# A change to a kernel

A Trainium2 kernel in Tile. Each change is traced through the code before it is run; then its result is given, and at the end why.

## The inputs

From the reference program:

~~~python
D_MODEL = 1024
BATCH = 1
SEQ = 512
DEPTH = 2
CTX_LEN = 256
GRID_W = 64
EPS = 1e-6
ROPE_BASE = 10000.0
Q_BLOCK = 128
f32 = jnp.float32
H_A = 4
DH_A = 64
DV_A = 2 * DH_A
A_W = H_A * DV_A
H_B = 4
DH_B = 128
B_W = H_B * DH_B
GDN_CHUNK = 64
CONV_K = 5
H_C = 8
DH_C = 128
WIN_R = 8
WIN_C = 16
MIX_ODD = H_C * DH_C
MIX_EVEN = A_W + B_W
EVEN_IN = 3 * A_W + 4 * B_W + 4 * H_B
EVEN_CUTS = [A_W, 2 * A_W, 3 * A_W, 3 * A_W + 3 * B_W, 3 * A_W + 4 * B_W]
FF_HIDDEN = ((8 * D_MODEL // 3 + 255) // 256) * 256
N_EVEN = (DEPTH + 1) // 2
N_ODD = DEPTH // 2
kernel_name = "hybrid_diffattn_gdn_natten_trunk"
_drawn_inputs = setup_inputs
def setup_inputs(seed: int = 0) -> dict:
    key = jax.random.key(seed)
    ks = jax.random.split(key, 24)
    d = D_MODEL
    nrm = lambda k, shape, s: jax.random.normal(k, shape, f32) * s
    dt = jnp.exp(jax.random.uniform(ks[17], (N_EVEN, 2, H_B), f32, math.log(1e-3), math.log(1e-1)))
    return {
        "x": nrm(ks[0], (BATCH, SEQ, d), 1.0),
        "c": nrm(ks[1], (BATCH, d), 1.0),
        "ctx": nrm(ks[2], (BATCH, CTX_LEN, d), 1.0),
        "c_ctx": nrm(ks[3], (d,), 1.0),
        "ada_w": nrm(ks[4], (DEPTH, d, 6 * d), 0.5 * d ** -0.5),
        "ada_b": nrm(ks[5], (DEPTH, 6 * d), 0.01),
        "norm_mix": 1.0 + nrm(ks[6], (DEPTH, d), 0.02),
        "norm_ffn": 1.0 + nrm(ks[7], (DEPTH, d), 0.02),
        "ffn_w_in": nrm(ks[8], (DEPTH, d, 2 * FF_HIDDEN), d ** -0.5),
        "ffn_w_out": nrm(ks[9], (DEPTH, FF_HIDDEN, d), FF_HIDDEN ** -0.5),
        "even_w_in": nrm(ks[10], (N_EVEN, d, EVEN_IN), d ** -0.5),
        "even_w_out": nrm(ks[11], (N_EVEN, MIX_EVEN, d), MIX_EVEN ** -0.5),
        "diff_qk_gain": 1.0 + nrm(ks[12], (N_EVEN, 2, DH_A), 0.02),
        "diff_lambda": nrm(ks[13], (N_EVEN, 4, DH_A), 0.1),
        "diff_subln": 1.0 + nrm(ks[14], (N_EVEN, DV_A), 0.02),
        "gdn_conv": nrm(ks[15], (N_EVEN, CONV_K, 3 * B_W), CONV_K ** -0.5),
        "gdn_a_log": jnp.log(jax.random.uniform(ks[16], (N_EVEN, 2, H_B), f32, 1.0, 16.0)),
        "gdn_dt_bias": dt + jnp.log(-jnp.expm1(-dt)),
        "gdn_norm": 1.0 + nrm(ks[18], (N_EVEN, DH_B), 0.02),
        "odd_w_in": nrm(ks[19], (N_ODD, d, 3 * MIX_ODD), d ** -0.5),
        "odd_w_out": nrm(ks[20], (N_ODD, MIX_ODD, d), MIX_ODD ** -0.5),
        "na_qk_gain": 1.0 + nrm(ks[21], (N_ODD, 2, DH_C), 0.02),
        "na_rpb": nrm(ks[22], (N_ODD, H_C, 2 * WIN_R - 1, 2 * WIN_C - 1), 0.02),
    }
def setup_inputs(seed=0):
    import zlib
    import numpy as np
    out = dict(_drawn_inputs(seed))
    spreads = {}
    factors = {'ada_b': 3.51,
     'norm_mix': 8.0,
     'norm_ffn': 6.656,
     'diff_qk_gain': 8.0,
     'diff_lambda': 8.0,
     'diff_subln': 58.067,
     'gdn_norm': 8.0,
     'na_qk_gain': 8.0,
     'na_rpb': 200.0}
    for name, (base, spread) in spreads.items():
        noise = np.random.default_rng([zlib.crc32(name.encode()), seed]).standard_normal(out[name].shape)
        drawn = base * np.exp(spread * noise) if base else spread * noise
        out[name] = __import__('jax').numpy.asarray(drawn.astype(out[name].dtype))
    for name, factor in factors.items():
        out[name] = (out[name] * factor).astype(out[name].dtype)
    return out
~~~

## The kernel

This version passes the check below. Parts that the changes do not touch are left out, as marked.

~~~python
import math
from contextlib import ExitStack
import concourse.bass as bass
import concourse.tile as tile
from concourse import mybir
F32 = mybir.dt.float32
F32R = mybir.dt.float32r
I32 = mybir.dt.int32
AF = mybir.ActivationFunctionType
ALU = mybir.AluOpType
AX = mybir.AxisListType
PSUM = bass.MemoryType.PSUM
D = 1024
NC_TOK = 256
NL_TOK = 512
NT = NC_TOK + NL_TOK
KT = 8
EPS = 1e-6
HID_T = 22
GROUPS = [(0, 6), (6, 5), (11, 6), (17, 5)]
CTX = slice(0, 256)
LAT = slice(256, 768)
# ... lines 23 to 26 left out
def const_layout():
# ... lines 28 to 40 left out
    for b in (16, 32, 64):
        c = np.arange(64)
        colf = 2 * b * (c // b) + c % b
        rp, rb = p // (2 * b), (p // b) % 2
# ... lines 45 to 54 left out
    return np.concatenate(parts, axis=1)
# ... lines 56 to 59 left out
def lab(name):
    LAB[0] = name
    MARK(name)
class Weave:
    SPAN = 30000
    def __init__(self, tc):
        self.tc = tc
        self.base = tc.cur_priority
        self.pc = {}
        self.t = 0.0
        self.s = []
        self.done = set()
    def add(self, gen, prio, name=None, after=(), cls=0):
# ... lines 73 to 97 left out
def build(tc, a, out, dbg=None):
    nc = tc.nc
    V, G, S, T, DMA = nc.vector, nc.gpsimd, nc.scalar, nc.tensor, nc.sync
    es = ExitStack()
    with es:
        cp = es.enter_context(tc.tile_pool(name="cp", bufs=1))
        hp = es.enter_context(tc.tile_pool(name="hp", bufs=1))
        wp = es.enter_context(tc.tile_pool(name="wp", bufs=4))
        def ct(name, shape, dt=F32):
            return cp.tile(shape, dt, name=name, tag=name)
        cst = ct("cst", [128, CONST.shape[1]])
        DMA.dma_start(out=cst, in_=a["cst"])
# ... lines 110 to 112 left out
        ident, ones = cc("ident"), cc("le")[:, 127:128]
# ... lines 114 to 121 left out
            st = wp.tile([128, n], F32, name="st", tag="st", bufs=2)
# ... lines 123 to 125 left out
        def wsplit(src, n):
            st = wstage(src, n)
            hi = wp.tile([128, n], F32R, name="whi", tag="whi", bufs=3)
            lo = wp.tile([128, n], F32R, name="wlo", tag="wlo", bufs=3)
            S.activation(out=hi, in_=st, func=AF.Copy)
            V.tensor_tensor(out=lo, in0=st, in1=hi.bitcast(F32), op=ALU.subtract)
            return hi, lo
        nops = []
        dep = mybir.DependencyInfo(mybir.DependencyClass.Sync, mybir.DependencyReason.DATA)
        def mm3(ps, pairs, pace=0):
            n = 3 * len(pairs)
            c = 0
            for wh, wl, xh, xl in pairs:
                for p, q in ((wh, xh), (wh, xl), (wl, xh)):
                    r = T.matmul(out=ps, lhsT=p, rhs=q, start=(c == 0), stop=(c == n - 1))
                    if pace and c % pace == 0 and len(nops) >= 2:
                        tc.add_manual_dep(r.ins, nops[-2].name, dep, reason="pace")
                    if pace and (c % pace == pace - 1 or c == n - 1):
                        g = G.engine_nop()
                        tc.add_manual_dep(g.ins, r.ins.name, dep, reason="pace")
                        nops.append(g.ins)
                    c += 1
        def rsqrt(pool, v, n, tag="rs"):
            y = pool.tile([128, n], F32, name="rs_y", tag=tag + "y")
            t = pool.tile([128, n], F32, name="rs_t", tag=tag + "t")
            vh = pool.tile([128, n], F32, name="rs_v", tag=tag + "v")
            V.tensor_scalar(out=y.bitcast(I32), in0=v.bitcast(I32), scalar1=1, scalar2=None, op0=ALU.logical_shift_right)
            V.tensor_scalar(out=y.bitcast(I32), in0=y.bitcast(I32), scalar1=-1.0, scalar2=float(0x5F375A86), op0=ALU.mult, op1=ALU.add)
            V.tensor_scalar(out=vh, in0=v, scalar1=-0.5, scalar2=None, op0=ALU.mult)
            for _ in range(3):
                V.tensor_tensor(out=t, in0=y, in1=y, op=ALU.mult)
                V.tensor_tensor(out=t, in0=t, in1=vh, op=ALU.mult)
                V.scalar_tensor_tensor(out=y, in0=t, scalar=1.5, in1=y, op0=ALU.add, op1=ALU.mult)
            return y
        scT = ct("scT", [128, KT, 32])
        V.memset(scT, 0.0)
        S.activation(out=scT[:, :, 0:2], in_=cvec, func=AF.Silu)
        scal = {}
# ... lines 164 to 166 left out
        def ada_gen(l, b, psp, mk, stage=None, gap=1200, kg=KT):
            lab(f"ada{l}{b}")
            sc = ct(f"scal{l}{b}", [128, 2, 16])
            for hf in range(2):
                row = cp.tile([128, 256], F32, name="adrow", tag="adrow")
                for k in range(KT):
                    st = (stage or wstage)(a["ada_w"][l, b, hf, k], 1024)
                    if k % kg == 0:
                        acc = psp.tile([128, 256], F32, name="adacc", tag=mk)
                    for j in range(4):
                        T.matmul(
                            out=acc[32 * j:32 * j + 32, :], lhsT=scT[:, k, :], rhs=st[:, 256 * j:256 * j + 256],
                            start=(k % kg == 0), stop=(k % kg == kg - 1), tile_position=(0, 32 * j),
                        )
                    if k == kg - 1:
                        V.tensor_copy(out=row, in_=acc)
                    elif k % kg == kg - 1:
                        V.tensor_tensor(out=row, in0=acc, in1=row, op=ALU.add)
                    yield 450, gap
                tp = psp.tile([128, 2, 128], F32, name="adtp", tag=mk)
                for q in range(2):
                    T.transpose(out=tp[:, q, :], in_=row[:, q * 128:q * 128 + 128], identity=ident)
                for s in range(2):
                    o = 16 * b + 8 * hf
                    V.tensor_tensor(
                        out=sc[:, s, 8 * hf:8 * hf + 8].rearrange("p (j q) -> p j q", q=2),
                        in0=tp.rearrange("p q (j u) -> p j q u", u=32)[:, :, :, s],
                        in1=ada_b[:, l, o:o + 8].rearrange("p (j q) -> p j q", q=2), op=ALU.add,
                    )
            names = [("sh_m", "sc_m"), ("g_m", "sh_f"), ("sc_f", "g_f")][b]
            for i, nm in enumerate(names):
                for s in range(2):
                    v = sc[:, s, 8 * i:8 * i + 8]
                    if nm.startswith("sc"):
                        w = 0 if nm == "sc_m" else 1
                        t = ct(f"gain{l}{w}{s}", [128, KT])
                        V.scalar_tensor_tensor(out=t, in0=v, scalar=1.0, in1=nrm[:, l, w, :], op0=ALU.add, op1=ALU.mult)
                        scal[l, "a_m" if w == 0 else "a_f", s] = t
                    else:
                        scal[l, nm, s] = v
            yield 500, 0
        def new_h(lat_only=False):
            hi = [hp.tile([128, NT], F32R, name=f"hhi{k}", tag=f"hhi{k}") for k in range(KT)]
            lo = [hp.tile([128, NT], F32R, name=f"hlo{k}", tag=f"hlo{k}") for k in range(KT)]
            return hi, lo
        def norm_mod(x, av, sv, pool, psp, mk, lat_only=False, perm=False):
            lab("norm")
            c0 = 256 if lat_only else 0
            tts = list(range(c0 // 128, 6))
            segs = ([] if lat_only else [(1, CTX)]) + [(0, LAT)]
            ssq = pool.tile([128, NT], F32, name="ssq", tag="ssq", bufs=1)
            for k in range(KT):
                sq = ssq if k == 0 else pool.tile([128, NT], F32, name="sq", tag="sq", bufs=2)
                S.activation(out=sq[:, c0:], in_=x[k][:, c0:], func=AF.Square)
                if k:
                    G.tensor_tensor(out=ssq[:, c0:], in0=ssq[:, c0:], in1=sq[:, c0:], op=ALU.add)
            sp = psp.tile([128, 512], F32, name="sp", tag=mk)
            for tt in tts:
                T.matmul(out=sp[:, tt:tt + 1], lhsT=ssq[:, tt * 128:tt * 128 + 128], rhs=ones, start=True, stop=True)
            ms = pool.tile([128, 6], F32, name="ms", tag="ms", bufs=1)
            t0 = tts[0]
            V.tensor_scalar(out=ms[:, t0:], in0=sp[:, t0:6], scalar1=1.0 / D, scalar2=EPS, op0=ALU.mult, op1=ALU.add)
            r = rsqrt(pool, ms[:, t0:], 6 - t0)
            rb = pool.tile([128, NT], F32, name="rb", tag="rb", bufs=1)
            for _, sl in segs:
                bp = psp.tile([128, 512], F32, name="bp", tag=mk)
                n = sl.stop - sl.start
                for i in range(n // 128):
                    c = sl.start // 128 + i - t0
                    T.matmul(out=bp[:, i * 128:i * 128 + 128], lhsT=r[:, c:c + 1].to_broadcast([128, 128]), rhs=ident, start=True, stop=True)
                S.activation(out=rb[:, sl], in_=bp[:, 0:n], func=AF.Copy)
            hi, lo = new_h()
            for k in range(KT):
                t = pool.tile([128, NT], F32, name="nt", tag="nt", bufs=2)
                for s, sl in segs:
                    o, i0, i1 = t[:, sl], x[k][:, sl], rb[:, sl]
                    if perm and s == 0:
                        o = o.rearrange("p (c r) -> p r c", r=8)
                        i0 = i0.rearrange("p (r c) -> p r c", r=8)
                        i1 = i1.rearrange("p (r c) -> p r c", r=8)
                    V.scalar_tensor_tensor(out=o, in0=i0, scalar=av[s][:, k:k + 1], in1=i1, op0=ALU.mult, op1=ALU.mult)
                    S.activation(out=hi[k][:, sl], in_=t[:, sl], func=AF.Identity, bias=sv[s][:, k:k + 1])
                    V.scalar_tensor_tensor(
                        out=lo[k][:, sl], in0=t[:, sl], scalar=sv[s][:, k:k + 1], in1=hi[k][:, sl].bitcast(F32),
# ... lines 251 to 256 stand in the diff
        dr = es.enter_context(tc.tile_pool(name="dr", bufs=1, space=bass.MemoryType.DRAM))
        kx.mixd = [dr.tile([128, NT], F32, name=f"mixd{i}", tag=f"mixd{i}") for i in range(4)]
        kx.mixa = [dr.tile([128, NT], F32, name=f"mixa{i}", tag=f"mixa{i}") for i in range(4)]
        kx.qkvd = [[dr.tile([128, 772], F32, name=f"qkvd{i}{z}", tag=f"qkvd{i}{z}") for z in range(3)] for i in range(4)]
        kx.x1d = [dr.tile([128, NT], F32, name=f"x1d{c}", tag=f"x1d{c}") for c in range(KT)]
        kx.rawd = [dr.tile([128, 6, 256], F32, name=f"rawd{i}", tag=f"rawd{i}") for i in range(6)]
        kx.sgd = [dr.tile([128, NT], F32, name=f"sgd{i}", tag=f"sgd{i}") for i in range(4)]
        with tc.tile_pool(name="x0", bufs=1) as x0p, tc.tile_pool(name="x0s", bufs=2, space=PSUM) as x0s:
            x = []
            for k in range(KT):
                t = x0p.tile([128, NT], F32, name=f"x0_{k}", tag=f"x0_{k}")
                DMA.dma_start(out=t, in_=a["xT"][:, k, :])
                x.append(t)
            def stage0(src, n):
                st = x0p.tile([128, n], F32, name="st0", tag="st0", bufs=12)
                if src is not None:
                    DMA.dma_start(out=st, in_=src)
                return st
            ada_block(0, 0, x0s, "a", stage=stage0)
            hi, lo = norm_mod(
                x, [scal[0, "a_m", 0], scal[0, "a_m", 1]], [scal[0, "sh_m", 0], scal[0, "sh_m", 1]], x0p, x0s, "n"
            )
        if dbg == "h0":
            for k in range(KT):
                t = cp.tile([128, 512], F32, name="dbg", tag="dbg")
                V.tensor_tensor(out=t, in0=hi[k][:, LAT].bitcast(F32), in1=lo[k][:, LAT].bitcast(F32), op=ALU.add)
                DMA.dma_start(out=out[:, k, :], in_=t)
            return
        x = l0_mixer(kx, hi, lo, es)
        if dbg == "x1":
            for k in range(KT):
                DMA.dma_start(out=out[:, k, :], in_=x[k][:, LAT])
            return
        if dbg == "c1":
            for k in range(KT):
# ... lines 292 to 310 stand in the diff
    tc, nc, a = kx.tc, kx.nc, kx.a
    V, G, S, T, DMA = nc.vector, nc.gpsimd, nc.scalar, nc.tensor, nc.sync
    DR = nc.gpsimd
    cc, ident, ones, wsplit, mm3, rsqrt, scal = kx.cc, kx.ident, kx.ones, kx.wsplit, kx.mm3, kx.rsqrt, kx.scal
    es, es2, es3 = ExitStack(), ExitStack(), ExitStack()
    with es:
        dn = es.enter_context(tc.tile_pool(name="dn", bufs=1))
        dp = es.enter_context(tc.tile_pool(name="dp", bufs=2, space=PSUM))
        mp = es2.enter_context(tc.tile_pool(name="mp", bufs=1))
        ma = es3.enter_context(tc.tile_pool(name="ma", bufs=1, side="right"))
        pp = es2.enter_context(tc.tile_pool(name="pp", bufs=2, space=PSUM))
        pq = es2.enter_context(tc.tile_pool(name="pq", bufs=1, space=PSUM))
        sp = es2.enter_context(tc.tile_pool(name="sp", bufs=1, space=PSUM))
        drp = es.enter_context(tc.tile_pool(name="drp", bufs=1, space=bass.MemoryType.DRAM))
        def mt(name, shape, bufs=1, dt=F32, tag=None):
            return mp.tile(shape, dt, name=name, tag=tag or name, bufs=bufs)
        def at(name, shape, bufs=1, dt=F32, tag=None):
            return ma.tile(shape, dt, name=name, tag=tag or name, bufs=bufs)
        def dps(n):
            return dp.tile([128, n], F32, name="d", tag="d")
        def pps(shape):
            return pp.tile(shape, F32, name="m", tag="m")
        def qps(shape):
            return pq.tile(shape, F32, name="p", tag="p")
        def load(name, shape):
            t = mt(name, shape)
            DMA.dma_start(out=t, in_=a[name])
# ... lines 338 to 367 left out
        def vpair(i):
# ... lines 369 to 371 left out
            for k0, k1 in ((0, 3), (3, 6), (6, 8)) if i == 0 else ((0, 4), (4, 8)):
                wh, wl = wsplit(a[f"w0v{i}"][:, k0 * n:k1 * n], (k1 - k0) * n)
# ... lines 374 to 386 left out
        def fm_unit(src, evict):
            wh, wl = wsplit(src, 1024)
# ... lines 389 to 579 left out
        def b_inv(h, d):
# ... lines 581 to 583 left out
            for b in (16, 32, 64):
                msk = cc(("yf" if d == 0 else "yb") + str(b))
                xsel = X.rearrange("p c (P two b) -> p (c P) two b", two=2, b=b)[:, :, d, :]
                np_ = 64 // b
# ... lines 588 to 614 left out
        def b_scan(h, d):
# ... lines 616 to 649 left out
            for stp, c in enumerate(order):
                u = mt("u", [128, 128], bufs=2)
                up = pps([128, 2, 128])
# ... lines 653 to 659 left out
                if stp < 5:
                    kg = mt("kg", [128, 128], bufs=2)
# ... lines 662 to 704 left out
        def a_dense(h):
            lab(f"Ad{h}")
            ws = [wsplit(a["w0qk"][h, half], 1024) for half in range(2)]
# ... lines 708 to 722 left out
        def a_prep(h, t0, ar):
            lab(f"Ap{h}")
            ss = at("ass", [128, 8])
            sq = scratch()[:, 0:512]
# ... lines 727 to 732 left out
            for z in range(2):
                av = ar[:, :, 128 * z:128 * z + 128].rearrange("p t (m f) -> p t m f", f=64)
                G.tensor_tensor(out=av, in0=av, in1=again[:, z, :].unsqueeze(1).unsqueeze(1).to_broadcast([128, 2, 2, 64]), op=ALU.mult)
            if t0 >= 2:
                xv = ar.rearrange("p t (g f two) -> p t g f two", g=4, two=2)
# ... lines 738 to 750 left out
            def fin():
                keep = LAB[0]
                lab(f"Ap{h}")
                for z in range(2):
                    ps = dps(256).rearrange("p (t i) -> p t i", i=128)
                    av = ar[:, :, 128 * z:128 * z + 128]
# ... lines 757 to 765 left out
        def g_unit(h):
            lab(f"G{h}")
            sg = dn.tile([128, 776], F32, name="cin", tag="cin", bufs=1)[:, 0:NT]
# ... lines 769 to 772 left out
        def sps(shape):
            return sp.tile(shape, F32, name="t", tag="t")
        lab("setupA")
        again = at("again", [128, 2, 64])
        DMA.dma_start(out=again, in_=a["again"])
        dlam = at("dlam", [128, 4, 64], tag="e", bufs=2)
        DMA.dma_start(out=dlam, in_=a["dlam"])
        subl = at("subl", [128, 1])
        DMA.dma_start(out=subl, in_=a["subl"])
# ... lines 782 to 785 left out
        V.tensor_tensor(out=lamt, in0=dl[:, :, 0, :], in1=dl[:, :, 1, :], op=ALU.mult)
        V.tensor_reduce(out=lam2, in_=lamt, op=ALU.add, axis=AX.X)
        S.activation(out=lam2, in_=lam2, func=AF.Exp)
        V.tensor_tensor(out=nlam, in0=lam2[:, 1:2], in1=lam2[:, 0:1], op=ALU.subtract)
        V.tensor_scalar(out=nlam, in0=nlam, scalar1=-LAM_INIT, scalar2=None, op0=ALU.add)
        subs = at("subs", [128, 1])
        V.tensor_scalar(out=subs, in0=subl, scalar1=1.0 - LAM_INIT, scalar2=None, op0=ALU.mult)
        def etile():
            return at("e", [128, NT], bufs=2)
        def a_attn(h):
# ... lines 796 to 809 left out
            def score(u, m):
# ... lines 811 to 816 left out
                ps = sp.tile([128, 1024], F32, name="S", tag="S")
# ... lines 818 to 822 left out
                nm = u.nm[:, m:m + 1]
# ... lines 824 to 835 left out
            def fin(u):
# ... lines 837 to 844 left out
                ov = sps([128, 128])
# ... lines 846 to 893 left out
        hi2, lo2 = {}, {}
        def split(k, m):
            hi2[k] = kx.hp.tile([128, NT], F32R, name=f"hhi{k}", tag=f"hhi{k}")
            lo2[k] = kx.hp.tile([128, NT], F32R, name=f"hlo{k}", tag=f"hlo{k}")
# ... lines 898 to 907 left out
        def out_part(xc, c, wh, wl, wo, kts):
            for s, sl in ((1, CTX), (0, LAT)):
                ps = dps(sl.stop - sl.start)
                mm3(ps, [
                    (wh[:, wo + 128 * i:wo + 128 * i + 128], wl[:, wo + 128 * i:wo + 128 * i + 128], hi2[k][:, sl], lo2[k][:, sl])
                    for i, k in enumerate(kts)
                ])
                V.scalar_tensor_tensor(
                    out=xc[:, sl], in0=ps, scalar=scal[0, "g_m", s][:, c:c + 1], in1=xc[:, sl], op0=ALU.mult, op1=ALU.add,
                )
        def out1():
# ... lines 919 to 924 left out
            for c in range(KT):
                xc = dn.tile([128, 776], F32, name="xc", tag=("cin", "xc")[c % 2])[:, 0:NT]
                DMA.dma_start(out=xc, in_=a["xT"][:, c, :])
                wh, wl = wsplit(a["w0outa"][c], 768)
                out_part(xc, c, wh, wl, 0, range(6))
                DMA.dma_start(out=kx.x1d[c], in_=xc)
# ... lines 931 to 938 left out
        for i, (nm, gen, deps) in enumerate(units):
            w.add(aged(filled(gen, fill.get(nm, 0))), 10 + i, nm, deps, DENSE)
# ... lines 941 to 947 left out
            w.add(b_post(h), 4, f"post{h}", {f"scan{h}0", f"scan{h}1"}, 0)
            deps = {f"Ap{h}"} | ({"vp1"} if h == 2 else set()) | ({f"att{h - 1}"} if h else set())
            w.add(a_attn(h), 5, f"att{h}", deps, 2)
        w.run()
        tc.cur_priority = w.pc[DENSE]
        es3.close()
# ... lines 954 to 972 stand in the diff
def full_ap(t):
    f = t[:]
    return bass.AP(f.tensor, f.offset, [[128, 128], [CS, 6], [1, 128]])
# ... lines 976 to 1000 stand in the diff
                ws = []
                for z in range(2):
                    ada_step()
                    lab(f"ffi{l}{gi}")
# ... lines 1005 to 1059 stand in the diff
                    for k in range(KT)
                ])
                evict(tt, ps)
        def head(h, qraw):
            hp2 = h % 2
            lab(f"L{h}d")
            raw = lp.tile([128, 10, 128], F32, name="raw", tag="raw", bufs=1)
            vt = lp.tile([128, 6, 128], F32, name="vt", tag="vt", bufs=2)
            ws = [wsplit(a["w1kv"][h, half], 1024) for half in range(2)]
            def ev(tt, ps):
                S.activation(out=raw[:, tt, :], in_=ps[:, 0:128], func=AF.Copy)
                S.activation(out=vt[:, tt, :], in_=ps[:, 128:256], func=AF.Copy)
            tm(ws, range(6), ev)
            bin_ = lp.tile([128, 256], F32, name="bin", tag="bin", bufs=2)
            bed = lp.tile([128, 128], F32, name="bed", tag="bed", bufs=2)
            DMA.dma_start(out=bin_, in_=a["rin"][h])
            DMA.dma_start(out=bed, in_=a["red"][h])
            lab(f"L{h}p")
            sq = lp.tile([128, 10, 128], F32, name="sq", tag="sq", bufs=1)
            S.activation(out=sq[:, 0:6, :], in_=raw[:, 0:6, :], func=AF.Square)
            S.activation(out=sq[:, 6:10, :], in_=qraw[:, :, 128 * hp2:128 * hp2 + 128], func=AF.Square)
            ss = lp.tile([128, 10], F32, name="ss", tag="ss", bufs=1)
            V.tensor_reduce(out=ss, in_=sq, op=ALU.add, axis=AX.X)
            V.tensor_scalar(out=ss, in0=ss, scalar1=1.0 / 128.0, scalar2=EPS, op0=ALU.mult, op1=ALU.add)
            r = kx.rsqrt(lp, ss, 10, tag="lr")
            V.tensor_scalar(out=r[:, 6:10], in0=r[:, 6:10], scalar1=128.0 ** -0.5, scalar2=None, op0=ALU.mult)
            G.tensor_tensor(out=raw[:, 0:6, :], in0=raw[:, 0:6, :], in1=r[:, 0:6].unsqueeze(2).to_broadcast([128, 6, 128]), op=ALU.mult)
            G.tensor_tensor(out=raw[:, 6:10, :], in0=qraw[:, :, 128 * hp2:128 * hp2 + 128],
# ... lines 1088 to 1105 stand in the diff
                    T.matmul(out=sc[0:64, 128:384], lhsT=qf[:, 0:64], rhs=kf[:, 0:256], start=True, stop=True)
                    T.matmul(out=sc[64:128, 128:384], lhsT=qf[:, 448:512], rhs=kf[:, 0:256], start=True, stop=True)
                else:
                    q = qf[:, 64 + 128 * qi:192 + 128 * qi]
                    T.matmul(out=sc[:, 0:256], lhsT=q, rhs=kf[:, 256 + 128 * qi:512 + 128 * qi], start=True, stop=True)
                    T.matmul(out=sc[:, 256:512], lhsT=q, rhs=kf[:, 0:256], start=True, stop=True)
                V.tensor_tensor(out=sc[:, 0:nl], in0=sc[:, 0:nl], in1=bed if edge else bin_, op=ALU.add)
                mx = lp.tile([128, 1], F32, name="mx", tag="mx", bufs=2)
                sm = lp.tile([128, 1], F32, name="sm", tag="sm", bufs=2)
                V.tensor_reduce(out=mx, in_=sc[:, 0:n], op=ALU.max, axis=AX.X)
                V.tensor_scalar(out=mx, in0=mx, scalar1=-1.0, scalar2=None, op0=ALU.mult)
                E = lp.tile([128, 512], F32, name="E", tag="E", bufs=2)
# ... lines 1118 to 1130 stand in the diff
                    T.matmul(out=ov[:, 0:64], lhsT=vt[:, 2, :], rhs=PT[:, 0, 0:64], start=False, stop=False)
                    T.matmul(out=ov[:, 64:128], lhsT=vt[:, 5, :], rhs=PT[:, 0, 64:128], start=False, stop=True)
                    segs = [(0, 64, 0), (64, 128, 448)]
                else:
                    for j, (vi, pi) in enumerate(((2 + qi, 0), (3 + qi, 1), (0, 2), (1, 3))):
                        T.matmul(out=ov, lhsT=vt[:, vi, :], rhs=PT[:, pi, :], start=(j == 0), stop=(j == 3))
                    segs = [(0, 128, 64 + 128 * qi)]
                for o0, o1, q0 in segs:
                    w = o1 - o0
                    S.activation(out=mixh[h][:, q0:q0 + w], in_=ov[:, o0:o1], func=AF.Copy)
                    V.tensor_tensor(out=mixl[h][:, q0:q0 + w], in0=ov[:, o0:o1], in1=mixh[h][:, q0:q0 + w].bitcast(F32), op=ALU.subtract)
        qraw = None
        for h in range(8):
            if h % 2 == 0:
                qraw = lp.tile([128, 4, 256], F32, name="qraw", tag="qraw", bufs=2)
                ws = [wsplit(a["w1q"][h // 2, half], 1024) for half in range(2)]
# ... lines 1147 to 1163 stand in the diff
    f = np.ascontiguousarray
    o = {}
    o["cst"] = f(CONST)
    xt = np.concatenate([g["ctx"][0], g["x"][0]], axis=0).T
    o["xT"] = f(xt.reshape(KT, 128, NT).transpose(1, 0, 2))
    cv = np.stack([g["c"][0], g["c_ctx"]], axis=-1)
    o["cT"] = f(cv.reshape(KT, 128, 2).transpose(1, 0, 2))
    o["ada_w"] = f(g["ada_w"].reshape(2, KT, 128, 3, 2, 1024).transpose(0, 3, 4, 1, 2, 5))
    o["ada_b"] = f(g["ada_b"].reshape(2, 48, 128).transpose(2, 0, 1))
    nr = np.stack([g["norm_mix"], g["norm_ffn"]], axis=1)
    o["nrm"] = f(nr.reshape(2, 2, KT, 128).transpose(3, 0, 1, 2))
    def fm(w, cols):
        kt = w.shape[0] // 128
        return w[:, cols].reshape(kt, 128, 128).transpose(1, 0, 2).reshape(128, kt * 128)
    def tmw(w):
        n = w.shape[1]
# ... lines 1180 to 1182 left out
    o["w0v0"] = f(tm8(np.concatenate([w[:, 1024:1280], w[:, 3584:3600]], axis=1)))
    o["w0v1"] = f(tm8(w[:, 1280:1536]))
    o["w0qk"] = f(np.stack([tmw(np.concatenate([w[:, 128 * h:128 * h + 128], w[:, 512 + 128 * h:640 + 128 * h]], axis=1)) for h in range(4)]))
    sl = lambda c: slice(c, c + 128)
    o["w0b"] = f(np.stack([np.stack([fm(w, sl(1536 + 512 * z + 128 * h)) for z in (1, 0, 2)]) for h in range(4)]))
    o["w0g"] = f(np.stack([fm(w, sl(3072 + 128 * h)) for h in range(4)]))
    wo = g["even_w_out"][0]
    rows = [slice(128 * k, 128 * k + 128) for k in (0, 1, 2, 4, 5, 6, 3, 7)]
    wo = np.concatenate([wo[r] for r in rows])
    o["w0outa"] = f(np.stack([fm(wo[:768], sl(128 * c)) for c in range(8)]))
    o["w0outb"] = f(wo[768:].reshape(2, 128, 2, 4, 128).transpose(2, 1, 3, 0, 4).reshape(2, 128, 1024))
    o["wfi"] = f(np.stack([np.stack([np.stack([fm(g["ffn_w_in"][l], sl(2816 * z + 128 * t)) for z in range(2)]) for t in range(22)]) for l in range(2)]))
    for gi, (t0, ng) in enumerate(GROUPS):
        o[f"wfo{gi}"] = f(np.stack([np.stack([fm(g["ffn_w_out"][l][128 * t0:128 * (t0 + ng)], sl(128 * c)) for c in range(8)]) for l in range(2)]))
# ... lines 1197 to 1203 stand in the diff
    o["dtb"] = bc(g["gdn_dt_bias"][0].reshape(8), (8,))
    o["dlam"] = bc(g["diff_lambda"][0], (4, 64))
    o["again"] = bc(g["diff_qk_gain"][0], (2, 64))
    o["subl"] = f(g["diff_subln"][0].reshape(128, 1))
    o["gdnn"] = f(g["gdn_norm"][0].reshape(128, 1))
    o["nag"] = f(g["na_qk_gain"][0].T)
    rp = g["na_rpb"][0]
    q = np.arange(128)
    ql, qr = q // 8, q % 8
    k = np.arange(256)
# ... lines 1214 to 1217 left out
    rin = rp[:, dr, np.clip(dc + 7, 0, 30)]
    o["rin"] = f(np.where(ok[None], rin, np.float32(NEG)).astype(np.float32))
    k = np.arange(128)
    kl, kr = k // 8, k % 8
    dr = kr[None, :] - qr[:, None] + 7
    qc = np.where(q < 64, q // 8, 56 + (q - 64) // 8)
    kc = np.where((q < 64)[:, None], kl[None, :], 48 + kl[None, :])
# ... lines 1225 to 1242 left out
~~~

## The check

Each version is built for the chip and then run in the instruction-level simulator with its race detector on. The run must end, and the outputs must be finite and agree with the reference within bounds. A version can fail by a data race, a semaphore race, a deadlock, NaN or inf, wrong values, a read of memory that it has not written, or a refusal by the build. The simulator fills memory that was never written with NaN and refuses most reads of bytes that still belong to an earlier tile. Tile gives a tile its slot at its first write; tiles of one tag take their slots in the order in which the code first writes them, while other ready work may be reordered; a deadlock over slots is found when the kernel is built.

## Change 1, to the kernel above

~~~diff
--- before.py
+++ after.py
@@ -251,6 +251,54 @@
                         op0=ALU.add, op1=ALU.subtract,
                     )
             return hi, lo
+        class Norm:
+            def __init__(self, x, l, w, pool, ps, segs):
+                self.x, self.pool, self.ps, self.segs = x, pool, ps, segs
+                self.av = [scal[l, "a_" + w, s] for s in range(2)]
+                self.sv = [scal[l, "sh_" + w, s] for s in range(2)]
+                self.ssq = [None] * len(segs)
+                self.h = None
+            def tile(self, name, n, bufs=1):
+                return self.pool.tile([128, n], F32, name=name, tag=name, bufs=bufs)
+            def acc(self, k, i, eng=None):
+                s, sl, view = self.segs[i]
+                n = sl.stop - sl.start
+                first = self.ssq[i] is None
+                if first:
+                    self.ssq[i] = self.tile(f"ssq{i}", n)
+                sq = self.ssq[i] if first else self.tile("sq", 256, 2)
+                v = view(self.x[k])
+                S.activation(out=sq.rearrange("p (a b) -> p a b", b=v.shape[2]) if len(v.shape) == 3 else sq, in_=v, func=AF.Square)
+                if not first:
+                    (eng or G).tensor_tensor(out=self.ssq[i], in0=self.ssq[i], in1=sq, op=ALU.add)
+            def finish(self, i):
+                s, sl, view = self.segs[i]
+                n = sl.stop - sl.start
+                m = n // 128
+                if self.h is None:
+                    self.h = new_h()
+                hi, lo = self.h
+                sp = self.ps.tile([128, 8], F32, name="sp", tag="C")
+                for j in range(m):
+                    T.matmul(out=sp[:, j:j + 1], lhsT=self.ssq[i][:, 128 * j:128 * j + 128], rhs=ones, start=True, stop=True)
+                ms = self.tile("ms", m)
+                V.tensor_scalar(out=ms, in0=sp[:, 0:m], scalar1=1.0 / D, scalar2=EPS, op0=ALU.mult, op1=ALU.add)
+                r = rsqrt(self.pool, ms, m)
+                rb = self.ps.tile([128, n], F32, name="rb", tag="C")
+                for j in range(m):
+                    T.matmul(out=rb[:, 128 * j:128 * j + 128], lhsT=r[:, j:j + 1].to_broadcast([128, 128]), rhs=ident, start=True, stop=True)
+                for k in range(KT):
+                    t = self.tile("nt", 256, 2)
+                    v = view(self.x[k])
+                    o, rv = t, rb
+                    if len(v.shape) == 3:
+                        o, rv = (z.rearrange("p (a b) -> p a b", b=v.shape[2]) for z in (t, rb))
+                    V.scalar_tensor_tensor(out=o, in0=v, scalar=self.av[s][:, k:k + 1], in1=rv, op0=ALU.mult, op1=ALU.mult)
+                    S.activation(out=hi[k][:, sl], in_=t, func=AF.Identity, bias=self.sv[s][:, k:k + 1])
+                    V.scalar_tensor_tensor(
+                        out=lo[k][:, sl], in0=t, scalar=self.sv[s][:, k:k + 1], in1=hi[k][:, sl].bitcast(F32),
+                        op0=ALU.add, op1=ALU.subtract,
+                    )
         env = dict(locals())
         import types
         kx = types.SimpleNamespace(**env)
@@ -292,19 +340,38 @@
                 DMA.dma_start(out=out[:, k, 0:256], in_=x[k][:, CTX])
                 DMA.dma_start(out=out[:, k, 256:512], in_=x[k][:, CTX])
             return
-        ffn(kx, x, 0, False)
+        n1 = []
+        def next_norm():
+            n1.append(kx.Norm(x, 1, "m", kx.np, kx.gs, SEG_PERM))
+            return n1[0]
+        ffn(kx, x, 0, kx.n0, next_norm)
         if dbg == "x2":
             for k in range(KT):
                 DMA.dma_start(out=out[:, k, :], in_=x[k][:, LAT])
             return
-        l1_mixer(kx, x)
+        n2 = l1_mixer(kx, x, n1[0])
         if dbg == "x3":
             for k in range(KT):
                 DMA.dma_start(out=out[:, k, :], in_=x[k][:, LAT])
             return
-        ffn(kx, x, 1, True)
+        ffn(kx, x, 1, n2, None)
         for k in range(KT):
             DMA.dma_start(out=out[:, k, :], in_=x[k][:, LAT])
+class PS:
+    BUFS = {"A": 3, "B": 3, "C": 2}
+    def __init__(self, pool):
+        self.pool = pool
+    def tile(self, shape, dt=F32, name=None, tag=None):
+        return self.pool.tile(shape, dt, name=name, tag=tag, bufs=self.BUFS[tag])
+def seg(s, a, b):
+    return (s, slice(a, b), lambda x: x[:, a:b])
+def pview(x, a, b):
+    return x[:, LAT].rearrange("p (r c) -> p c r", r=8)[:, a // 8:b // 8, :]
+def pseg(a, b):
+    return (0, slice(256 + a, 256 + b), lambda x: pview(x, a, b))
+SEG_NAT = [seg(1, 0, 256), seg(0, 256, 512), seg(0, 512, 768)]
+SEG_PERM = [seg(1, 0, 256), pseg(0, 256), pseg(256, 512)]
+SEG_LAT = [pseg(0, 256), pseg(256, 512)]
 def tok_off(c):
     return 128 * c if c < 2 else 260 + 128 * (c - 2)
 def l0_mixer(kx, hi, lo, xes):
@@ -954,19 +1021,37 @@
         xp = xes.enter_context(tc.tile_pool(name="xp", bufs=1, side="right"))
         x = [xp.tile([128, NT], F32, name=f"x{k}", tag=f"x{k}") for k in range(KT)]
         lab("out2")
+        wo = [wsplit(a["w0outb"][z], 1024) for z in range(2)]
+        for c in range(KT):
+            DMA.dma_start(out=x[c], in_=kx.x1d[c])
         mix_in(6, kx.mixa[3])
         g = kx.wstage(None, 1024)[:, 0:NT]
         DMA.dma_start(out=g, in_=kx.sgd[3])
         m = last[0].rearrange("p c i -> p (c i)")
         V.tensor_tensor(out=m, in0=m, in1=g, op=ALU.mult)
         split(7, m)
-        for z in range(2):
-            wh, wl = wsplit(a["w0outb"][z], 1024)
-            for c in range(4 * z, 4 * z + 4):
-                DMA.dma_start(out=x[c], in_=kx.x1d[c])
-                out_part(x[c], c, wh, wl, 256 * (c % 4), [6, 7])
         es2.close()
         w.close()
+    kx.np = xes.enter_context(tc.tile_pool(name="np", bufs=1, side="right"))
+    kx.gs = PS(xes.enter_context(tc.tile_pool(name="gs", bufs=1, space=PSUM)))
+    kx.n0 = kx.Norm(x, 0, "f", kx.np, kx.gs, SEG_NAT)
+    for i, (s, sl, idx) in enumerate(((1, CTX, (0,)), (0, LAT, (1, 2)))):
+        lab("out2")
+        for c in range(KT):
+            ps = kx.gs.tile([128, sl.stop - sl.start], F32, name="o", tag="AB"[c % 2])
+            wh, wl = wo[c // 4]
+            o = 256 * (c % 4)
+            mm3(ps, [
+                (wh[:, o + 128 * i:o + 128 * i + 128], wl[:, o + 128 * i:o + 128 * i + 128], hi2[k][:, sl], lo2[k][:, sl])
+                for i, k in enumerate((6, 7))
+            ])
+            V.scalar_tensor_tensor(
+                out=x[c][:, sl], in0=ps, scalar=scal[0, "g_m", s][:, c:c + 1], in1=x[c][:, sl], op0=ALU.mult, op1=ALU.add,
+            )
+            for q in idx:
+                kx.n0.acc(c, q, V if c >= 5 else G)
+        for q in idx:
+            kx.n0.finish(q)
     return x
 DEFER = 3
 CS = 8 * (16 * 128 + 16)
@@ -976,25 +1061,56 @@
 def diag_ap(t):
     f = t[:]
     return bass.AP(f.tensor, f.offset, [[16 * 128 + 16, 48], [128, 16], [1, 16]])
-def ffn(kx, x, l, lat_only):
+def ffn(kx, x, l, nm, next_norm):
     tc, nc, a = kx.tc, kx.nc, kx.a
     V, G, S, T, DMA = nc.vector, nc.gpsimd, nc.scalar, nc.tensor, nc.sync
-    scal = kx.scal
-    segs = [(0, LAT)] if lat_only else [(1, CTX), (0, LAT)]
-    with tc.tile_pool(name="fp", bufs=2) as fp, tc.tile_pool(name="fs", bufs=2, space=PSUM) as fs:
-        hi, lo = kx.norm_mod(
-            x, [scal[l, "a_f", 0], scal[l, "a_f", 1]], [scal[l, "sh_f", 0], scal[l, "sh_f", 1]], fp, fs, "ax", lat_only
-        )
+    scal, gs = kx.scal, kx.gs
+    lat = l == 1
+    segs = [(0, LAT)] if lat else [(1, CTX), (0, LAT)]
+    fine = [(s, sl) for s, sl, _ in nm.segs]
+    hi, lo = nm.h
+    def xv(c, sl):
+        return pview(x[c], sl.start - 256, sl.stop - 256) if lat else x[c][:, sl]
+    with tc.tile_pool(name="fp", bufs=2) as fp:
         def astage(src, n):
             st = fp.tile([128, n], F32, name="ast", tag="ast", bufs=2)
             DMA.dma_start(out=st, in_=src)
             return st
         def adas():
             for b in range(3):
-                yield from kx.ada_gen(1, b, fs, "ax", stage=astage, kg=KT)
+                yield from kx.ada_gen(1, b, gs, "C", stage=astage, kg=KT)
         ada_it = adas() if l == 0 else iter(())
         def ada_step():
             next(ada_it, None)
+        def up(mh, ml, ws, sl):
+            n = sl.stop - sl.start
+            pss = []
+            for z in range(2):
+                ps = gs.tile([128, n], F32, name="f", tag="AB"[z])
+                wh, wl = ws[z]
+                kx.mm3(ps, [
+                    (wh[:, k * 128:k * 128 + 128], wl[:, k * 128:k * 128 + 128], hi[k][:, sl], lo[k][:, sl])
+                    for k in range(KT)
+                ])
+                pss.append(ps)
+            sg = fp.tile([128, n], F32, name="sg", tag="sg", bufs=2)
+            S.activation(out=sg, in_=pss[0], func=AF.Silu)
+            V.tensor_tensor(out=sg, in0=pss[1], in1=sg, op=ALU.mult)
+            S.activation(out=mh[:, sl], in_=sg, func=AF.Copy)
+            V.tensor_tensor(out=ml[:, sl], in0=sg, in1=mh[:, sl].bitcast(F32), op=ALU.subtract)
+        def down(mids, c, ws, s, sl, i):
+            wh, wl = ws
+            ps = gs.tile([128, sl.stop - sl.start], F32, name="f", tag="AB"[i % 2])
+            kx.mm3(ps, [
+                (wh[:, k * 128:k * 128 + 128], wl[:, k * 128:k * 128 + 128], mh[:, sl], ml[:, sl])
+                for k, (mh, ml) in enumerate(mids)
+            ])
+            o = xv(c, sl)
+            if lat:
+                ps = ps.rearrange("p (c r) -> p c r", r=8)
+            V.scalar_tensor_tensor(
+                out=o, in0=ps, scalar=scal[l, "g_f", s][:, c:c + 1], in1=o, op0=ALU.mult, op1=ALU.add,
+            )
         for gi, (t0, ng) in enumerate(GROUPS):
             mids = []
             for t in range(t0, t0 + ng):
@@ -1005,55 +1121,50 @@
                     ws.append(kx.wsplit(a["wfi"][l, t, z], 1024))
                 mh = fp.tile([128, NT], F32R, name="mh", tag="mh", bufs=8)
                 ml = fp.tile([128, NT], F32R, name="ml", tag="ml", bufs=8)
-                for s, sl in segs:
-                    n = sl.stop - sl.start
-                    pss = []
-                    for z in range(2):
-                        ps = fs.tile([128, n], F32, name="f", tag="f", bufs=6)
-                        wh, wl = ws[z]
-                        kx.mm3(ps, [
-                            (wh[:, k * 128:k * 128 + 128], wl[:, k * 128:k * 128 + 128], hi[k][:, sl], lo[k][:, sl])
-                            for k in range(KT)
-                        ])
-                        pss.append(ps)
-                    sg = fp.tile([128, n], F32, name="sg", tag="sg", bufs=2)
-                    S.activation(out=sg, in_=pss[0], func=AF.Silu)
-                    V.tensor_tensor(out=sg, in0=pss[1], in1=sg, op=ALU.mult)
-                    S.activation(out=mh[:, sl], in_=sg, func=AF.Copy)
-                    V.tensor_tensor(out=ml[:, sl], in0=sg, in1=mh[:, sl].bitcast(F32), op=ALU.subtract)
+                for s, sl in (segs if t else fine):
+                    up(mh, ml, ws, sl)
                 mids.append((mh, ml))
-            for c in range(KT):
+            tail = 3 if gi == len(GROUPS) - 1 and next_norm else 0
+            nn = next_norm() if tail else None
+            cnt = 0
+            for c in range(KT - tail):
                 ada_step()
                 lab(f"ffo{l}{gi}")
-                wh, wl = kx.wsplit(a[f"wfo{gi}"][l, c], 128 * ng)
+                ws = kx.wsplit(a[f"wfo{gi}"][l, c], 128 * ng)
                 for s, sl in segs:
-                    n = sl.stop - sl.start
-                    ps = fs.tile([128, n], F32, name="f", tag="f", bufs=6)
-                    kx.mm3(ps, [
-                        (wh[:, k * 128:k * 128 + 128], wl[:, k * 128:k * 128 + 128], mids[k][0][:, sl], mids[k][1][:, sl])
-                        for k in range(ng)
-                    ])
-                    V.scalar_tensor_tensor(
-                        out=x[c][:, sl], in0=ps, scalar=scal[l, "g_f", s][:, c:c + 1], in1=x[c][:, sl],
-                        op0=ALU.mult, op1=ALU.add,
-                    )
-def l1_mixer(kx, x):
+                    down(mids, c, ws, s, sl, cnt)
+                    cnt += 1
+                if nn:
+                    for q in range(3):
+                        nn.acc(c, q)
+            if tail:
+                for _ in range(8):
+                    ada_step()
+                cs = range(KT - tail, KT)
+                wss = {c: kx.wsplit(a[f"wfo{gi}"][l, c], 128 * ng) for c in cs}
+                for q, sls in ((0, (CTX,)), (1, (LAT,))):
+                    lab(f"ffo{l}{gi}")
+                    for c in cs:
+                        for sl in sls:
+                            down(mids, c, wss[c], 1 - q, sl, cnt)
+                            cnt += 1
+                        for i in ((0,), (1, 2))[q]:
+                            nn.acc(c, i, V)
+                    for i in ((0,), (1, 2))[q]:
+                        nn.finish(i)
+def l1_mixer(kx, x, nm):
     tc, nc, a = kx.tc, kx.nc, kx.a
     V, G, S, T, DMA = nc.vector, nc.gpsimd, nc.scalar, nc.tensor, nc.sync
-    scal, ident, mm3, wsplit = kx.scal, kx.ident, kx.mm3, kx.wsplit
-    with tc.tile_pool(name="l1n", bufs=1) as np_, tc.tile_pool(name="l1ns", bufs=2, space=PSUM) as nps:
-        hi, lo = kx.norm_mod(
-            x, [scal[1, "a_m", 0], scal[1, "a_m", 1]], [scal[1, "sh_m", 0], scal[1, "sh_m", 1]], np_, nps, "m", perm=True
-        )
-    with tc.tile_pool(name="l1", bufs=2) as lp, tc.tile_pool(name="l1d", bufs=3, space=PSUM) as dp, \
-            tc.tile_pool(name="l1s", bufs=2, space=PSUM) as sp, tc.tile_pool(name="l1m", bufs=3, space=PSUM) as pp:
+    scal, ident, mm3, wsplit, gs = kx.scal, kx.ident, kx.mm3, kx.wsplit, kx.gs
+    hi, lo = nm.h
+    with tc.tile_pool(name="l1", bufs=2) as lp:
         nag = lp.tile([128, 2], F32, name="nag", tag="nag", bufs=1)
         DMA.dma_start(out=nag, in_=a["nag"])
         mixh = [lp.tile([128, 512], F32R, name=f"mh{k}", tag=f"mh{k}", bufs=1) for k in range(KT)]
         mixl = [lp.tile([128, 512], F32R, name=f"ml{k}", tag=f"ml{k}", bufs=1) for k in range(KT)]
         def tm(ws, tts, evict):
             for tt in tts:
-                ps = dp.tile([128, 256], F32, name="d", tag="d")
+                ps = gs.tile([128, 256], F32, name="d", tag="A")
                 mm3(ps, [
                     (hi[k][:, tt * 128:tt * 128 + 128], lo[k][:, tt * 128:tt * 128 + 128],
                      ws[k // 4][0][:, (k % 4) * 256:(k % 4) * 256 + 256], ws[k // 4][1][:, (k % 4) * 256:(k % 4) * 256 + 256])
@@ -1088,18 +1199,18 @@
                             in1=r[:, 6:10].unsqueeze(2).to_broadcast([128, 4, 128]), op=ALU.mult)
             T_ = lp.tile([128, 10, 128], F32, name="T_", tag="T_", bufs=2)
             for c0, c1, z in ((0, 4, 1), (4, 6, 1), (6, 10, 0)):
-                ps = pp.tile([128, 4, 128], F32, name="m", tag="m")
+                ps = gs.tile([128, 4, 128], F32, name="m", tag="B")
                 for i in range(c1 - c0):
                     T.transpose(out=ps[:, i, :], in_=raw[:, c0 + i, :], identity=ident)
                 S.activation(out=T_[:, c0:c1, :], in_=ps[:, 0:c1 - c0, :], func=AF.Copy, scale=nag[:, z:z + 1])
             lab(f"L{h}a")
             kf = T_[:, 0:6, :].rearrange("p t i -> p (t i)")
             qf = T_[:, 6:10, :].rearrange("p t i -> p (t i)")
-            for qi in range(4):
+            for qi in (3, 0, 1, 2):
                 edge = qi == 3
                 nl = 128 if edge else 256
                 n = nl + 256
-                sc = sp.tile([128, 512], F32, name="sc", tag="sc")
+                sc = gs.tile([128, 512], F32, name="sc", tag="C")
                 if edge:
                     T.matmul(out=sc[0:64, 0:128], lhsT=qf[:, 0:64], rhs=kf[:, 256:384], start=True, stop=True)
                     T.matmul(out=sc[64:128, 0:128], lhsT=qf[:, 448:512], rhs=kf[:, 640:768], start=True, stop=True)
@@ -1118,13 +1229,13 @@
                 S.activation(out=E[:, 0:n], in_=sc[:, 0:n], func=AF.Exp, bias=mx, accum_out=sm)
                 V.reciprocal(out=sm, in_=sm)
                 G.tensor_scalar(out=E[:, 0:n], in0=E[:, 0:n], scalar1=sm, scalar2=None, op0=ALU.mult)
-                tp = pp.tile([128, 4, 128], F32, name="m", tag="m")
+                tp = gs.tile([128, 4, 128], F32, name="m", tag="B")
                 nt = n // 128
                 for i in range(nt):
                     T.transpose(out=tp[:, i, :], in_=E[:, 128 * i:128 * i + 128], identity=ident)
                 PT = lp.tile([128, 4, 128], F32, name="PT", tag="PT", bufs=2)
                 S.activation(out=PT[:, 0:nt, :], in_=tp[:, 0:nt, :], func=AF.Copy)
-                ov = pp.tile([128, 128], F32, name="m", tag="m")
+                ov = gs.tile([128, 128], F32, name="m", tag="B")
                 if edge:
                     T.matmul(out=ov, lhsT=vt[:, 0, :], rhs=PT[:, 1, :], start=True, stop=False)
                     T.matmul(out=ov, lhsT=vt[:, 1, :], rhs=PT[:, 2, :], start=False, stop=False)
@@ -1147,17 +1258,35 @@
                 tm(ws, range(2, 6), lambda tt, ps: S.activation(out=qraw[:, tt - 2, :], in_=ps, func=AF.Copy))
             head(h, qraw)
         lab("out1")
-        for c in range(KT):
-            wh, wl = wsplit(a["w1out"][c], 1024)
-            ps = dp.tile([128, 512], F32, name="d", tag="d")
+        n2 = kx.Norm(x, 1, "f", kx.np, gs, SEG_LAT)
+        def oproj(c, wh, wl, hs, a0, a1, i):
+            ps = gs.tile([128, a1 - a0], F32, name="o", tag="A")
             mm3(ps, [
-                (wh[:, k * 128:k * 128 + 128], wl[:, k * 128:k * 128 + 128], mixh[k], mixl[k]) for k in range(KT)
+                (wh[:, k * 128:k * 128 + 128], wl[:, k * 128:k * 128 + 128], mixh[h][:, a0:a1], mixl[h][:, a0:a1])
+                for k, h in enumerate(hs)
             ])
-            xv = x[c][:, LAT].rearrange("p (r c) -> p r c", r=8)
+            o = pview(x[c], a0, a1)
             V.scalar_tensor_tensor(
-                out=xv, in0=ps.rearrange("p (c r) -> p r c", r=8), scalar=scal[1, "g_m", 0][:, c:c + 1], in1=xv,
+                out=o, in0=ps.rearrange("p (c r) -> p c r", r=8), scalar=scal[1, "g_m", 0][:, c:c + 1], in1=o,
                 op0=ALU.mult, op1=ALU.add,
             )
+        TAIL = 2
+        for c in range(KT - TAIL):
+            wh, wl = wsplit(a["w1outa"][c], 896)
+            oproj(c, wh, wl, range(7), 0, 512, c)
+        wt = {c: wsplit(a["w1outa"][c], 896) for c in range(KT - TAIL, KT)}
+        for c, (wh, wl) in wt.items():
+            oproj(c, wh, wl, range(7), 0, 256, c)
+        wb = wsplit(a["w1outb"], 1024)
+        for half in range(2):
+            if half:
+                for c, (wh, wl) in wt.items():
+                    oproj(c, wh, wl, range(7), 256, 512, c)
+            for c in range(KT):
+                oproj(c, wb[0][:, 128 * c:128 * c + 128], wb[1][:, 128 * c:128 * c + 128], (7,), 256 * half, 256 * half + 256, c)
+                n2.acc(c, half, V if c >= 5 else G)
+            n2.finish(half)
+    return n2
 def layout(inp):
     import numpy as np
     g = {k: np.asarray(v) for k, v in inp.items()}
@@ -1197,7 +1326,9 @@
     w = g["odd_w_in"][0]
     o["w1q"] = f(np.stack([tmw(w[:, 256 * i:256 * i + 256]) for i in range(4)]))
     o["w1kv"] = f(np.stack([tmw(np.concatenate([w[:, sl(1024 + 128 * h)], w[:, sl(2048 + 128 * h)]], axis=1)) for h in range(8)]))
-    o["w1out"] = f(np.stack([fm(g["odd_w_out"][0], sl(128 * c)) for c in range(8)]))
+    wo = g["odd_w_out"][0]
+    o["w1outa"] = f(np.stack([fm(wo[:896], sl(128 * c)) for c in range(8)]))
+    o["w1outb"] = f(wo[896:])
     o["convw"] = f(g["gdn_conv"][0].reshape(5, 12, 128).transpose(2, 1, 0))
     bc = lambda v, s: f(np.broadcast_to(v[None], (128,) + s))
     o["alog"] = bc(g["gdn_a_log"][0].reshape(8), (8,))
~~~

### Trace

1. Hunks in order.
 - `class Norm` adds per-segment tiles `ssq{i}`, `sq`, `ms`, `nt`, `rs*`, PSUM tag "C", and new `hhi`/`hlo` tiles.
 - `build` passes `kx.n0`, `next_norm` and `n2` between stages.
 - `PS` defines PSUM tags A, B, C with 3, 3, 2 slots; `seg`, `pseg` and `pview` define views.
 - `l0_mixer` splits `w0outb` earlier, closes its pools, opens `np` and `gs`, and projects CTX then LAT.
 - `ffn` uses `gs`, a permuted latent order for l=1, and a three-column tail for l=0.
 - `l1_mixer` uses `gs`, puts query block 3 first, and splits the output projection into heads 0..6 and head 7.
 - `layout` replaces `w1out` by `w1outa` and `w1outb`.

2. PSUM budget. `BUFS = {"A": 3, "B": 3, "C": 2}` makes 8 slots. The widest tile is [128, 512] fp32, 2048 bytes, one bank, so 8 banks exactly. Is another PSUM pool open at the same time? `kx.gs` is entered after `with es` ends, so `dp` is gone. `es2.close()` removed `pp`, `pq` and `sp`, and `x0s` ended earlier. The new `ffn` and `l1_mixer` open no PSUM pool. It fits.

3. Names. `env = dict(locals())` stands after `class Norm`, so `kx.Norm` exists. `new_h`, `ones`, `ident`, `rsqrt` and `scal` are closures of `build`. `kx.np` and `kx.gs` are set before `kx.n0`. `next_norm` runs in the last group of `ffn` l=0 and needs `scal[1,"a_m",s]`, written at the end of ada block b=0, on step 17. Groups 0 to 2 call `ada_step` 12+8, 10+8 and 12+8 times, 58 in all, above the 51 yields of three blocks. Both keys exist, and `"f"` for l=1 exists before `n2`.

4. Norm arithmetic. Every segment has n=256, so `self.tile("sq", 256, 2)` matches `ssq{i}`, and m=2. The `sp` matmuls have `start=True` in distinct columns. Per the Trainium skill's PSUM page such a matmul clears bits and not data, and nothing accumulates, so column 0 survives column 1. `rb` columns 0..127 and 128..255 are written before they are read. `V.scalar_tensor_tensor(out=o, in0=v, ... in1=rv` has one PSUM tensor input, the SBUF `x` being the other, which is legal. The G additions touch only SBUF.

5. Permuted view. `pview(x, 0, 256)` is columns 0..31 by 8 rows, shape [128,32,8]; the second half is columns 32..63. `sq.rearrange(..., b=8)` is also [128,32,8]. Index c*8+r agrees with `norm_mod`'s `o.rearrange("p (c r) -> p r c", r=8)`. Output slices 256..511 and 512..767 cover LAT. For l=1 `down` uses `pview(x[c], 0, 512)`, [128,64,8], with `ps` rearranged alike, and updates each token once.

6. Can the `hhi6` slot deadlock at the end of `l0_mixer`? `kx.n0.finish(0)` comes before the LAT matmuls in the code, yet writes new `hi[6]` and `hi[7]`, whose single slots hold `hi2[6]` and `hi2[7]`. The last readers of those are the i=1 matmuls of c=0..7. These need A/B slots, freed by evictions into `x[c][:, LAT]`. `finish(0)` reads `x[k][:, CTX]`, disjoint from that. Even a whole-tile dependency would wait only for the STTs writing `nt`, those for k=6 and k=7 included. The two `nt` slots let both run once k=4 and k=5 are finished, without needing `hi[6]`. The i=1 `acc` calls use `sq` and `ssq1`/`ssq2`, on which no pending finish holds a slot. The LAT work is therefore ready, releases `hhi6`, and the blocked activation follows. No cycle forms.

7. Weight slots, tags `whi` and `wlo`, 3 each. `wo` keeps 2, and no printed `wsplit` follows until the first `ffn` weights, by which time its readers have been traced. The body of `mix_in` is left out. The FFN tail `wss` keeps 3 for c=5,6,7 with no other split before its last `down`. In `l1_mixer` `wt` keeps 2 and `wb` takes the third after c=5's projection, which comes earlier in the code and depends on none of them. `st` has 2 slots, each released after the split's two reads.

8. Tag C. `ada_gen` holds `adacc` across yields, and `finish` needs `sp` then `rb`. By step 3 ada is exhausted before n1's first finish, and n0's finish precedes `ffn`'s ada. `rb` of one finish and `sp` of the next fit in two slots. In `l1_mixer` `sc` finds two, as before.

9. Old `h` against new `h` elsewhere. `nn.finish(0)` in the tail replaces n0's tiles; their readers are the `up` calls, all earlier, while `down` reads `mids`. `n2.finish(0)` replaces n1's tiles, last read by `tm`, which ended before "out1". No late reader remains.

10. FFN coverage. For t=0 `fine` gives three segments for l=0 (0..255, 256..511, 512..767) and two for l=1, filling the same columns as `segs`. The l=1 norm leaves CTX unwritten, and all l=1 reads begin at 256. The tail runs c=5,6,7 with `1 - q`: s=1 for CTX, s=0 for LAT. c=0..4 have both before it. `acc` counts each c once per segment: 5 calls, then 3, total 8.

11. Output projection. For c=0..5 heads 0..6 cover 0..511. For c=6,7 columns 0..255 come first and 256..511 at half=1. Head 7 is added for every c in each half before `n2.acc(c, half)`. `w1outa[c]` is [128, 896], and the last slice 768..895 fits. `w1outb` is `wo[896:]`, [128,1024]; slice 128c has head-7 rows as K and output columns as M, which matches `fm`.

12. Order (3,0,1,2). The edge block uses n=384, and reads of `E` and `PT` are limited to `n` and `nt`=3, all written. `mixh` segments 0..63 and 448..511 with 64+128*qi still cover 512 columns. The flags on `ov` are unchanged.

13. Space. During `l1_mixer`, `lp` is about 78.8 KB, `x` 24.6, `hp` 49.2, `wp` 32.8 and `np` 7.3, about 192.6 KB in decimal units. The usable 208 KiB is 213.0 KB, leaving some 20 KB for `cp`. The width of `cst` lies in omitted lines, so the total cannot be closed. `ffn` needs less, since `norm_mod`'s 18 KiB went away.

14. Moved loads. `DMA.dma_start(out=x[c], in_=kx.x1d[c])` now precedes `mix_in`; `x1d` is written in `out1` for every c, and DRAM tiles are dependency-tracked. `x` is fully loaded before either segment is updated.

15. Weighing. No certain fault was found. The riskiest new access is the write of `hi[6]` in `finish(0)` ahead of the LAT readers of `hi2[6]`. It is closed as step 6 traces: the LAT readers, whose A/B slots are freed by their own evictions, wait for nothing behind that write. Remaining doubts are the unseen `cp` size and omitted helper bodies. The forecast is a pass.

Verdict before the run: it passes the check (chance of passing: 80 in 100).

### Result

The version passed the check.

## Why change 1 passed

A near version deadlocked:

~~~text
DeadlockException: Deadlock detected!
Tile whi_15654 (needed by I-15656, InstActivation from kernel.py::130) is waiting for a slot of tag 'whi' (without tag= or offset=, a tile's tag is its name) of pool 'wp' (bufs=3); all of that tag's slots are held by whi_15567, whi_15573, whi_15579.
Tile st_15989 (needed by I-15990, InstDMACopy from kernel.py::124) is waiting for a slot of tag 'st' (without tag= or offset=, a tile's tag is its name) of pool 'wp' (bufs=2); all of that tag's slots are held by st_15652, st_15983.
If the tiles on a line above must be live at the same time, raise bufs= for their tag or give some of them another tag.
[cut]
~~~

From that version to this one:

~~~diff
--- before.py
+++ after.py
@@ -1271,5 +1271,5 @@
                 op0=ALU.mult, op1=ALU.add,
             )
-        TAIL = 3
+        TAIL = 2
         for c in range(KT - TAIL):
             wh, wl = wsplit(a["w1outa"][c], 896)
~~~

The place where it could most easily have broken is the weight slots in the output projection. `whi` and `wlo` have `bufs=3`. With `TAIL = 2`, `wt` keeps the splits of c=6 and 7 until `oproj(c, wh, wl, range(7), 256, 512, c)` at half 1. The third slot is freed once c=5 has been projected, and `wb = wsplit(a["w1outb"], 1024)` takes it.

With `TAIL = 3`, `wt` covers c=5, 6 and 7, so it holds all three slots. The message shows `whi_15654` waiting while `whi_15567`, `whi_15573` and `whi_15579` hold the tag; these are likely `wb` and the three `wt` splits.

The half-1 readers of `wt` do not use `wb`, but they cannot run ahead. Every `oproj` takes PSUM tag "A", and tiles of one tag are first written in code order. The eight head-7 tiles of half 0 come first and need `wb`. The cycle is `wb`, `wt` release, tag "A" order, `wb`. The stuck `st_15652` is likely `wb`'s staging tile; the later `st` wait follows from it.

The deciding rule, slots given at first write and in code order within a tag, comes from the statement of the check; the message confirms the full tag.

The trace in hindsight. The forecast was right. Step 7 decided it: `wt` keeps 2 of 3 slots and `wb` takes the one c=5 frees. It did not say why `wt` must stay held past `wb`'s first use, which is the order of tag "A"; with two kept splits the count suffices without it. Step 15 ranked `hi[6]` in `finish(0)` as the riskiest place, while the near version broke at the slots of step 7. Step 13 left the size of `cp` open and step 7 left the body of `mix_in` open; the pass settles both for the build and the simulator, and no chip run is shown.

To carry over. When a change keeps several split weights live across a later split of the same tag, count kept tiles plus the new one against `bufs`. Then check whether the kept tiles' last readers write a PSUM tag whose earlier tiles in code order need the new split.
